# A change to a kernel

A Trainium2 kernel in raw Bass. Each change is traced through the code before it is run; then its result is given, and at the end why.

## The inputs

From the reference program:

~~~python
D_MODEL = 2048
BATCH = 1
SEQ = 256
DEPTH = 1
DEC_BATCH = 8
DEC_SEQ = 1
PAST_LEN = 2048
PAGE_SIZE = 128
POOL_WINDOWS = (2, 4, 8, 16)
POOL_GROUPS = 4
POOL_DIM = D_MODEL
POOL_GC = POOL_DIM // POOL_GROUPS
POOL_BUF = 15
D_INNER = 2 * D_MODEL
SSD_HEAD_DIM = 64
SSD_HEADS = D_INNER // SSD_HEAD_DIM
SSD_GROUPS = 8
SSD_HPG = SSD_HEADS // SSD_GROUPS
D_STATE = 128
CONV_WIDTH = 4
CONV_DIM = D_INNER + 2 * SSD_GROUPS * D_STATE
SSD_CHUNK = 128
N_MEM = 256
MEM_HEADS = 4
MEM_HEAD_DIM = 128
MEM_DIM = MEM_HEADS * MEM_HEAD_DIM
D_FF = -(-8 * D_MODEL // (3 * 256)) * 256
IN_DIM = POOL_DIM + D_INNER + CONV_DIM + SSD_HEADS + 2 * D_MODEL
SPLIT_1 = POOL_DIM
SPLIT_2 = SPLIT_1 + D_INNER
SPLIT_3 = SPLIT_2 + CONV_DIM
SPLIT_4 = SPLIT_3 + SSD_HEADS
SPLIT_5 = SPLIT_4 + D_MODEL
ALPHA = (2 * DEPTH) ** 0.25
BETA = (8 * DEPTH) ** -0.25
LN_EPS = 1e-5
RMS_EPS = 1e-5
kernel_name = 'hybrid_pool_ssd_memory_decoder_step'
~~~

The reference program's inputs, by name, type and shape:

~~~text
x_prompt: float32 [1, 256, 2048]
x_sample: float32 [8, 1, 2048]
mem_prompt: float32 [1, 256, 2048]
state_ssd: float32 [1, 8, 64, 64, 128]
state_conv: float32 [1, 8, 3, 6144]
state_pool: float32 [1, 8, 15, 2048]
cache_mem_k: float32 [1, 8, 256, 4, 128]
cache_mem_v: float32 [1, 8, 256, 4, 128]
w_in: float32 [1, 2048, 16448]
w_pool: float32 [1, 4, 512, 512]
pool_scale: float32 [1, 2048]
w_pool_br: float32 [1, 2048, 2048]
conv_w: float32 [1, 4, 6144]
conv_b: float32 [1, 6144]
dt_bias: float32 [1, 64]
a_log: float32 [1, 64]
d_skip: float32 [1, 64]
ssd_norm_w: float32 [1, 4096]
w_ssd_br: float32 [1, 4096, 2048]
w_out: float32 [1, 2048, 2048]
ln_mix_g: float32 [1, 2048]
ln_mix_b: float32 [1, 2048]
w_mq: float32 [1, 2048, 512]
w_mk: float32 [1, 2048, 512]
w_mv: float32 [1, 2048, 512]
w_mo: float32 [1, 512, 2048]
ln_mem_g: float32 [1, 2048]
ln_mem_b: float32 [1, 2048]
w_ffn_gate: float32 [1, 2048, 5632]
w_ffn_up: float32 [1, 2048, 5632]
w_ffn_down: float32 [1, 5632, 2048]
ln_ffn_g: float32 [1, 2048]
ln_ffn_b: float32 [1, 2048]
~~~

## The kernel

This version passes the check below. Parts that the changes do not touch are left out, as marked.

~~~python
from contextlib import ExitStack, contextmanager
import math
import numpy as np
import concourse.bass as bass
from concourse import mybir
F32 = mybir.dt.float32
F32R = mybir.dt.float32r
ALU = mybir.AluOpType
ACT = mybir.ActivationFunctionType
AX_X = mybir.AxisListType.X
P = 128
D_MODEL = 2048
SEQ = 256
NSAMP = 8
T = SEQ + NSAMP
KT = D_MODEL // P
WINDOWS = (2, 4, 8, 16)
POOL_HIST = 15
GROUPS = 8
HPG = 8
HEADS = 64
D_INNER = 4096
# ... lines 23 to 25 left out
CT = CONV_DIM // P
CPG = CT // GROUPS
XPG = 4
YT = D_INNER // P
N_MEM = 256
MH = 4
MHD = 128
# ... lines 33 to 38 left out
RING = 4
# ... lines 40 to 44 left out
VEC_AT, _at = {}, 0
for _name, _n in VECS:
    VEC_AT[_name] = _at
    _at += _n
NVEC = _at
# ... lines 50 to 57 left out
U_Q = 2 * 4
U_MO = 8
U_F1 = (FT // 2) * 8
# ... lines 61 to 67 stand in the diff
class Tally:
    def __init__(self):
        self.base, self.k, self.per, self.reg = 0, 0, 0, None
    def add(self, n=1):
        self.k += n
        return self.now()
    def now(self, less=0):
        v = self.base + self.k - less
        return v if self.reg is None else self.reg * self.per + v
# ... lines 77 to 81 left out
def rounds(eng, n, tallies, per):
    with eng.Fori(0, n) as i:
        frozen = {}
        for name, p in per.items():
            t = tallies[name]
            t.base, t.k, t.per, t.reg = t.base + t.k, 0, p, i
        for name, t in tallies.items():
            if name not in per:
                frozen[name] = t.k
        yield i
        for name, p in per.items():
            assert tallies[name].k == p, (name, tallies[name].k, p)
        for name, t in tallies.items():
            assert name in per or t.k == frozen.get(name, 0), (name, t.k)
    for name, p in per.items():
        t = tallies[name]
        t.base, t.k, t.reg = t.base + n * p, 0, None
# ... lines 99 to 106 left out
def plan_pooling():
# ... lines 108 to 113 left out
    events, block, unit, item = [], 0, 0, 0
    for kind, i in order:
        e = Event(kind, i, block, unit, item)
        block, unit, item = block + len(e.blocks), e.end, item + e.tiles
# ... lines 118 to 126 left out
EVENTS, READ = plan_pooling()
def flat(ap):
    return ap.rearrange("p a b -> p (a b)")
def build(nc, a, o):
    ctx = ExitStack()
    with ctx:
        def sem(name):
            return ctx.enter_context(nc.semaphore(name))
# ... lines 135 to 149 left out
        resid = alloc(ctx, "resid", [P, KT, T])
        ident = alloc(ctx, "ident", [P, P])
        ones = alloc(ctx, "ones", [P, P])
        vec = alloc(ctx, "vec", [P, NVEC])
        rc = alloc(ctx, "rc", [P, 4, 16])
        phs = alloc(ctx, "phs", [P, KT, NSAMP])
        eps = alloc(ctx, "eps", [P, 2])
        total = alloc(ctx, "total", [P, T])
        dtxc = alloc(ctx, "dtxc", [P, GROUPS * NSAMP, XPG])
        decc = alloc(ctx, "decc", [P, GROUPS * NSAMP, XPG])
# ... lines 160 to 164 left out
        M = [ctx.enter_context(nc.psum_tensor(f"M{j}", [P, 512], F32)) for j in range(4)]
# ... lines 166 to 169 left out
        yH, yL = overlay(0, yH=([P, YT, T], F32R), yL=([P, YT, T], F32R))
        (zs, cumbc, xdt, BT, CTt, cbm, cmask, E, MM, Btok, bcs, R, cacc, dttok, ncum, wtok, dts, chist) = overlay(
# ... lines 172 to 175 left out
            wtok=([P, 2, HEADS],), dts=([P, YT, 2 * NSAMP],), chist=([P, CT, NSAMP],))
        SG = GROUPS * NSAMP
        KEEP = YB + (2 * KT * T + 4 * T + KT * 23 + 2 * T) * 4
        xsamp, zsamp, bcp, tails = overlay(
            KEEP, xsamp=([P, SG, XPG],), zsamp=([P, SG, XPG],), bcp=([P, SG],), tails=([P, CT, 11],))
        CS, prod = overlay(KEEP + (2 * XPG + 1) * SG * 4, CS=([P, SG, XPG],), prod=([P, XPG, P],))
        sqs = flat(prod[:, 0:2, :]).rearrange("p (s i) -> p s i", i=XPG)
        srstd = prod[:, 2, 0:SG]
        rstd = E[:, 0, 0:SEQ]
        xs = resid[:, 0:XPG, :]
        yg = resid[:, XPG:2 * XPG, :]
        wdt, hist, hpool, S, dAtok, pcol, pxs, ctmp = overlay(
            0, wdt=([P, KT, HEADS],), hist=([P, CT, NSAMP * 3],), hpool=([P, KT, NSAMP, POOL_HIST],),
            S=([HEADS, 8, T],), dAtok=([P, 2, HEADS],), pcol=([HEADS, 4],), pxs=([HEADS, 2 * NSAMP],),
            ctmp=([P, CT, NSAMP],))
        mixH, mixL, tmp, utail, sgA = overlay(
            YB, mixH=([P, KT, T], F32R), mixL=([P, KT, T], F32R), tmp=([P, 4, T],), utail=([P, KT, 23],),
            sgA=([P, 2, T],))
        UT = POOL_HIST + T
        V = flat(resid[:, :, :])[:, XPG * T:XPG * T + 4 * UT].rearrange("p (l j t) -> p l j t", l=2, j=2)
        U_AT = XPG * T + 4 * UT
        U = flat(resid[:, :, :])[:, U_AT:U_AT + 4 * UT].rearrange("p (r j t) -> p r j t", r=2, j=2)
        FST_AT = U_AT + 4 * UT
        fst = flat(resid[:, :, :])[:, FST_AT:FST_AT + XPG * P]
# ... lines 200 to 207 stand in the diff
            memraw=([P, 2, 4 * N_MEM],), PT=([P, 2, 512],), ssT=([P, 2, 32],),
            sP=([32, N_MEM],), sPT=([P, 2, 32],), smx=([P, 9],), snm=([P, 9],), srs=([P, 9],), sri=([P, 9],))
# ... lines 210 to 221 left out
        scr_bc = nc.dram_tensor("scr_bc", (GROUPS * NSAMP, P), F32, kind="Internal").ap()
        scr_cc = nc.dram_tensor("scr_cc", (GROUPS * NSAMP, P), F32, kind="Internal").ap()
        landed = [sem(f"landed{k}") for k in range(RING)]
        hi_ready, lo_ready, used = sem("hi_ready"), sem("lo_ready"), sem("used")
# ... lines 226 to 232 stand in the diff
            "y3_ready yh_ready yl_ready cum_in bc_out st_in0 st_in1 st_out0 st_out1 fst_out "
            "uraw pool_f mix_hi mix_lo wp_ready sgm br_read res_ready "
# ... lines 235 to 237 left out
            "h_read h_hi h_lo outs").split()}
# ... lines 239 to 256 left out
        def _(pe):
# ... lines 258 to 266 left out
            def unit(plan):
                u = t["unit"]
                assert u.base % RING == 0 and (u.reg is None or u.per % RING == 0)
                slot = u.k % RING
# ... lines 271 to 345 left out
            def rms():
                pe.wait_ge(s["sq_sum"], t["sq"].add())
                pe.matmul(M[0][:, 0:SEQ], ones[:, :], zs[:, 0, 0:SEQ], start=True, stop=True).then_inc(s["rms_ps"], 1)
# ... lines 349 to 364 left out
            bc_units(SETS[0], before=lambda q: pe.wait_ge(s["x_lo"], q // 4 + 2))
# ... lines 366 to 368 left out
            with rounds(pe, GROUPS - 1, t, dict(unit=U_BCX + U_Z, raw=6, xbc=6, xdt=2, m=8, btok=1, xw=1, sq=1,
                                                z=4, fst=1, sd=1)):
# ... lines 371 to 376 stand in the diff
                    if k >= 4:
                        kind, count = READ[k - 4]
# ... lines 379 to 382 left out
                if e.kind == "in":
                    if e.i < 2:
                        pe.wait_ge(s["z_ready"], t["z"].add(2))
                    if e.i == 2:
                        pe.wait_ge(s["fst_ready"], t["fst"].add())
                    if e.i == 3:
                        pe.wait_ge(s["sd_ready"], t["sd"].add())
                    block_units(xH, xL, KT, sets[0])
                    if e.i == 0:
                        state()
                    if e.i == 1:
                        rms()
                else:
                    pe.wait_ge(s["mix_lo"], e.needs)
                    for b in range(2):
                        unit([(kk * BLK + j * P, mixH[:, e.tile + kk, :], mixL[:, e.tile + kk, :], sets[b][j][:, 0:T],
                               kk == 0, kk == 3) for kk in range(4) for j in range(2)])
            def branch(H, L, kts, between=None, ready=None):
                pe.wait_ge(s["sgm"], START["sgm"] + t["sgm"].now())
                block_units(xH, xL, KT, SETS[0], between=between)
                pe.wait_ge(s["br_read"], START["br_read"] + t["br_read"].now())
                pe.wait_ge(s["mix_lo"], 2 * KT)
                if ready:
                    ready()
                block_units(H, L, kts, SETS[1])
# ... lines 408 to 416 stand in the diff
            pe.wait_ge(s["wp_ready"], 12)
# ... lines 418 to 425 stand in the diff
            def project(H, L, kts, pairs=4, first=0, before=None):
                with rounds(pe, pairs, t, dict(unit=2 * kts // 4 * (4 // pairs), res=16 // pairs)):
                    for b in range(8 // pairs):
                        pe.wait_ge(s["res_ready"], t["res"].now() + START["res_ready"] - 2)
                        block_units(H, L, kts, SETS[first + b % 2], before=before)
                        t["res"].add(2)
            def ln_sum():
                pe.wait_ge(s["sum_ready"], t["sum"].add())
                pe.wait_ge(s["res_ready"], t["res"].now() + START["res_ready"])
# ... lines 435 to 447 left out
            pe.wait_ge(s["sgm"], START["sgm"] + t["sgm"].now())
            pe.wait_ge(s["br_read"], START["br_read"] + t["br_read"].now())
# ... lines 450 to 452 left out
            X = G[1][0]
# ... lines 454 to 499 left out
            def values(b, out, between=None):
                for q in range(4):
                    slot = t["unit"].k % RING
# ... lines 503 to 571 left out
        def _(act):
            t = Tallies()
            def step(ins):
                ins.then_inc(act_step, 1)
                act.wait_ge(act_step, t["step"].add())
            def split(n):
                u = t["unit"]
                assert u.base % RING == 0 and (u.reg is None or u.per % RING == 0)
                for _ in range(n):
                    slot = u.k % RING
                    lap = u.base // RING + u.k // RING + 1
                    if u.reg is not None:
                        lap = u.reg * (u.per // RING) + lap
                    act.wait_ge(landed[slot], lap * 16)
                    act.wait_ge(used, u.add())
                    act.activation(whi[:, slot, :], raw[:, slot, :], ACT.Copy).then_inc(hi_ready, 1)
# ... lines 588 to 621 left out
            def group(last=False):
# ... lines 623 to 660 left out
                for i in range(XPG):
                    act.wait_ge(s["y3_ready"], t["y3"].add())
                    yt = t["g"].now() * XPG + i
                    dst = yH[:, yt:yt + 1, 0:SEQ] if isinstance(yt, int) else yH[:, bass.ds(yt, 1), 0:SEQ]
# ... lines 665 to 678 left out
            act.wait_ge(s["dt_u"], 1)
            act.activation(S[:, 6, :], S[:, 5, :], ACT.Ln).then_inc(s["dt_ln"], 1)
            silus(DESTS[0])
            split(1)
            act.wait_ge(s["dt_ready"], 1)
# ... lines 684 to 688 left out
            act.wait_ge(s["w_sum"], 1)
# ... lines 690 to 696 left out
            def high(e):
                for j in range(e.tiles):
# ... lines 699 to 702 left out
                    act.activation(mixH[:, e.tile + j, :], tmp[:, (e.item + j) % 4, :], ACT.Copy).then_inc(s["mix_hi"], 1)
            t["pu"].k = SPLIT_IN_SSD
            pooled = None
            for e in EVENTS:
                n = e.ahead - t["pu"].k
                t["pu"].add(n)
                if e.kind == "in":
# ... lines 710 to 718 left out
                    if e.i == 0:
                        act.wait_ge(s["tails_out"], 16)
                        act.wait_ge(s["fst_free"], GROUPS + 1)
                else:
                    split(n)
                    t["done"].add(2)
                if pooled:
                    high(pooled)
# ... lines 727 to 738 stand in the diff
                    act.activation(sgA[:, j, :], SETS[0][j][:, 0:T], ACT.Sigmoid).then_inc(s["sgm"], 1)
                t["br"].add(2)
            def merge():
                split(8)
                t["done"].add(8)
                i = t["mf"].now()
                for j in range(2):
                    act.wait_ge(s["br_read"], START["br_read"] + t["br"].now(1 - j))
                    act.activation(flat(mixH[:, bass.ds(i + j, 1), :]), tmp[:, j, :], ACT.Copy)\
                       .then_inc(s["mix_hi"], 1)
                t["mf"].add(2)
            with rounds(act, 8, t, dict(unit=8, done=8, br=2)):
# ... lines 751 to 763 stand in the diff
                merge()
            for b in range(8):
                if b % 2:
                    c = b // 2
                    act.wait_ge(s[f"mem_in{c % 2}"], 16 * (c // 2) + 16)
                    act.activation(flat(memH[:, 4 * c:4 * c + 4, :]), memraw[:, c % 2, :], ACT.Copy)\
# ... lines 770 to 772 left out
            def ln_stats(sqb, meanb, splits=0):
                act.wait_ge(s["ln_sum"], t["ln"].add())
                act.activation(meanb[:, :], M[0][:, 0:T], ACT.Copy, scale=1.0 / D_MODEL).then_inc(s["mean_ready"], 1)
# ... lines 776 to 788 left out
            def ln_high(c):
                act.wait_ge(s["xn_ready"], t["xn"].add())
                act.activation(flat(xH[:, 4 * c:4 * c + 4, :]), flat(resid[:, 4 * c:4 * c + 4, :]), ACT.Copy)\
                   .then_inc(s["x_hi"], 1)
            def keys(b):
                finished(4)
                for j in range(2):
                    act.activation(KTm[:, 2 * b + j, :], SETS[b][j][:, 0:N_MEM], ACT.Copy).then_inc(s["kt_ready"], 1)
# ... lines 797 to 801 left out
            def queries(b):
                finished(4)
                for j in range(2):
                    act.activation(qT[:, 2 * b + j, :], SETS[2 + b][j][:, 0:T], ACT.Copy).then_inc(s["q_ready"], 1)
# ... lines 806 to 821 left out
            def exps(h):
                act.wait_ge(s["mx_ready"], h + 1)
                for b in range(2):
                    n = 2 * h + b
                    act.activation(Pe[:, n, :], M[h][:, b * N_MEM:b * N_MEM + N_MEM], ACT.Exp, bias=snm[:, n:n + 1],
                                   scale=MHD ** -0.5, accum_out=srs[:, n:n + 1]).then_inc(s["p_ready"], 1)
# ... lines 828 to 834 left out
            act.activation(sP[:, :], G[1][0][0:32, 64:64 + N_MEM], ACT.Exp, bias=snm[0:32, 8:9],
                           scale=MHD ** -0.5, accum_out=srs[0:32, 8:9]).then_inc(s["sp_exp"], 1)
# ... lines 837 to 905 left out
        def _(dve):
            t = Tallies()
            def step(ins):
                ins.then_inc(dve_step, 1)
                dve.wait_ge(dve_step, t["step"].add())
            def mark(ins):
                ins.then_inc(dve_step, 1)
                return t["step"].add()
            def after(count):
                dve.wait_ge(dve_step, count)
            def split(n):
                u = t["unit"]
                for _ in range(n):
                    slot = u.k % RING
                    dve.wait_ge(hi_ready, u.add())
                    dve.tensor_tensor(wlo[:, slot, :], raw[:, slot, :], whi[:, slot, :].bitcast(F32), ALU.subtract)\
                       .then_inc(lo_ready, 1)
# ... lines 923 to 936 left out
            def conv_block():
# ... lines 938 to 953 left out
                for k in range(CONV_W - 1):
                    for j in range(2):
                        if k:
                            after(marks[j])
                        ins = dve.scalar_tensor_tensor(out=cacc[:, j, 0:SEQ], in0=R[:, j, k:k + SEQ], scalar=w(k, j),
# ... lines 959 to 966 left out
            for k in range(CONV_W - 1):
                dst = chist if k == 0 else ctmp
# ... lines 969 to 977 left out
            dve.tensor_scalar(S[:, 2, :], M[0][0:HEADS, 0:T], pcol[:, 0:1], None, ALU.add).then_inc(s["dt_z"], 1)
# ... lines 979 to 982 left out
            dve.tensor_scalar(S[:, 5, :], S[:, 4, :], 1.0, None, ALU.add).then_inc(s["dt_u"], 1)
            dve.wait_ge(s["dt_u"], 1)
# ... lines 985 to 988 left out
            dve.wait_ge(s["dt_ln"], 1)
# ... lines 990 to 996 left out
            dve.tensor_scalar(S[:, 0, :], S[:, 7, :], pcol[:, 3:4], None, ALU.mult).then_inc(s["dt_ready"], 1)
# ... lines 998 to 1000 left out
            dve.wait_ge(s["dA_tok_ps"], 1)
            dve.tensor_copy(flat(dAtok[:, :, :]), M[1][:, 0:2 * HEADS]).then_inc(s["dA_tok"], 1)
            dve.tensor_copy(flat(dttok[:, :, :]), M[1][:, P:P + 2 * HEADS]).then_inc(s["dA_tok"], 1)
            split(2)
            dve.wait_ge(s["cum_ps"], 1)
            dve.tensor_copy(S[:, 1, 0:SEQ], M[0][0:HEADS, 0:SEQ]).then_inc(s["cum_sb"], 1)
            split(2)
            dve.wait_ge(s["cumt_ps"], 1)
            step(dve.tensor_scalar(flat(ncum[:, :, :]), M[1][:, 256:256 + 2 * HEADS], -1.0, None, ALU.mult))
            dve.tensor_tensor(wtok[:, 0, :], ncum[:, 0, :], M[0][:, 384:384 + HEADS], ALU.add)
            dve.tensor_tensor(wtok[:, 1, :], ncum[:, 1, :], M[0][:, 384:384 + HEADS], ALU.add).then_inc(s["w_sum"], 1)
            finished(4)
            conv_block()
            def heads(h0, parts=(0, 1)):
                if 0 in parts:
                    exponents(h0)
                if 1 in parts:
                    for h in (h0, h0 + 1):
                        m = t["m"]
                        if h >= 3:
                            dve.wait_ge(s["y_done"], m.now(2))
                        dve.wait_ge(s["e_ready"], m.add())
                        dve.tensor_tensor(MM[:, h % 3, :], E[:, h % 2, :], cbm[:, :], ALU.mult).then_inc(s["m_ready"], 1)
            def exponents(h0):
                if h0 == 0:
                    dve.wait_ge(s["cum_in"], t["cum"].add() * 16)
                for h in (h0, h0 + 1):
                    if h >= 2:
                        dve.wait_ge(s["m_ready"], t["m"].now(1 - h % 2))
                    hc = t["g"].now() * HPG + h
                    n = [ncum[:, b, hc:hc + 1] if isinstance(hc, int) else ncum[:, b, bass.ds(hc, 1)] for b in range(2)]
                    dve.tensor_scalar(E[:, h % 2, 0:SEQ], cumbc[:, h, :], n[0], 0.0, ALU.add, ALU.min)
                    dve.tensor_scalar(E[:, h % 2, SEQ:384], cumbc[:, h, P:SEQ], n[1], 0.0, ALU.add, ALU.min)\
                       .then_inc(s["seg_ready"], 1)
            def group(last=False):
                gh = t["g"].now() * HPG
                gx = t["g"].now() * XPG
                per_head = (lambda x, b: x[:, b, gh:gh + HPG]) if isinstance(gh, int) else (
                    lambda x, b: x[:, b, bass.ds(gh, HPG)])
                split(2)
                exponents(0)
                dve.wait_ge(s["xtok_ps"], t["xtok"].add())
                gb = t["g"].now() * NSAMP
                own = (lambda x: x[:, gb:gb + NSAMP]) if isinstance(gb, int) else (lambda x: x[:, bass.ds(gb, NSAMP)])
                dve.tensor_tensor(own(bcp), BT[:, SEQ:T], CTt[:, SEQ:T], ALU.mult).then_inc(s["bcp_ready"], 1)
                for b in range(2):
                    dve.tensor_tensor(xdt[:, b, :].rearrange("p (h c) -> p h c", h=HPG),
                                      M[b][:, :].rearrange("p (h c) -> p h c", h=HPG),
                                      per_head(dttok, b).rearrange("p (h o) -> p h o", o=1).to_broadcast([P, HPG, 64]),
                                      ALU.mult).then_inc(s["xdt_ready"], 1)
# ... lines 1051 to 1061 left out
                dve.wait_ge(s["y_done"], t["m"].now())
                for b in range(2):
                    ins = dve.tensor_tensor(xdt[:, b, :].rearrange("p (h c) -> p h c", h=HPG),
# ... lines 1065 to 1073 left out
                for i in range(XPG):
                    split(1)
                    if i < 2:
                        for k in (2 * i, 2 * i + 1):
                            ins = dve.scalar_tensor_tensor(out=yg[:, k, 0:SEQ], in0=xs[:, k, 0:SEQ],
                                                           scalar=vcol("d_skip", gx + k),
                                                           in1=M[k // 2][:, (k % 2) * SEQ:(k % 2) * SEQ + SEQ],
                                                           op0=ALU.mult, op1=ALU.add)
                            if k == 3:
                                yd = mark(ins)
                    if i == 2:
                        dve.wait_ge(s["z_ready"], t["z"].add(XPG))
                        dve.tensor_copy(rows(zsamp), zs[:, :, SEQ:T])
                        after(yd)
                        for k in range(XPG):
                            dve.tensor_tensor(yg[:, k, 0:SEQ], yg[:, k, 0:SEQ], zs[:, k, 0:SEQ], ALU.mult)\
                               .then_inc(s["y2_ready"], 1)
                for k in (1, 3):
                    dve.wait_ge(s["sq_ready"], t["sq"].add(2))
                    sq_pair = mark(dve.tensor_tensor(zs[:, k - 1, 0:SEQ], zs[:, k - 1, 0:SEQ], zs[:, k, 0:SEQ], ALU.add))
                if not last:
                    t["done"].add(4)
                    conv_block()
                after(sq_pair)
# ... lines 1098 to 1107 left out
                for i in range(XPG):
                    dve.scalar_tensor_tensor(out=yg[:, i, 0:SEQ], in0=yg[:, i, 0:SEQ], scalar=vcol("norm_w", gx + i),
                                             in1=rstd, op0=ALU.mult, op1=ALU.mult).then_inc(s["y3_ready"], 1)
# ... lines 1111 to 1123 left out
            dve.tensor_copy(decc[:, :, :].rearrange("p (g b) i -> p g i b", g=GROUPS),
                            dts[:, :, NSAMP:2 * NSAMP].rearrange("p (g i) b -> p g i b", g=GROUPS))
            with rounds(dve, GROUPS - 1, t, dict(unit=20, done=20, raw=6, m=8, g=1, xtok=1, cb=1,
                                                 z=4, sd=1, yh=4, cum=1, sq=4, step=STEPS)):
                group()
            group(last=True)
            dve.wait_ge(s["tails_out"], 16)
# ... lines 1131 to 1136 stand in the diff
                    dve.tensor_tensor(mixL[:, e.tile + j, :], tmp[:, (e.item + j) % 4, :],
                                      mixH[:, e.tile + j, :].bitcast(F32), ALU.subtract).then_inc(s["mix_lo"], 1)
# ... lines 1139 to 1174 left out
            for e in EVENTS:
# ... lines 1176 to 1189 left out
                else:
                    dve.wait_ge(used, t["done"].now() + RING)
                    for j in range(4):
# ... lines 1193 to 1218 stand in the diff
                for j in range(2):
# ... lines 1220 to 1238 stand in the diff
                   .then_inc(s["sy_ready"], 1)
                step(dve.tensor_tensor(by_group(CS), by_group(CS), per_tile("norm_w"), ALU.mult))
                dve.wait_ge(s["ssd_ready"], 1)
                step(dve.reciprocal(srstd, srstd))
                dve.tensor_tensor(CS[:, :, :], CS[:, :, :], per_sample(srstd), ALU.mult).then_inc(s["sy_ready"], 1)
            def samples_low():
                dve.wait_ge(s["syh_ready"], 1)
                dve.tensor_tensor(yL[:, :, SEQ:T].rearrange("p (g i) b -> p g i b", g=GROUPS),
                                  CS[:, :, :].rearrange("p (g b) i -> p g i b", g=GROUPS),
                                  yH[:, :, SEQ:T].rearrange("p (g i) b -> p g i b", g=GROUPS).bitcast(F32), ALU.subtract)\
                   .then_inc(s["syl_ready"], 1)
            def merge():
                i = t["mh"].now()
                dve.wait_ge(s["sgm"], START["sgm"] + t["sg"].add(2))
                finished(12)
                for j in range(2):
                    r = flat(resid[:, bass.ds(i + j, 1), :])
                    step(dve.tensor_tensor(tmp[:, j, :], SETS[1][j][:, 0:T], sgA[:, j, :], ALU.mult))
                    dve.tensor_tensor(tmp[:, j, :], tmp[:, j, :], r, ALU.add).then_inc(s["br_read"], 1)
                    t["br"].add()
                for j in range(2):
                    dve.wait_ge(s["mix_hi"], t["mh"].add() + 2 * KT)
# ... lines 1261 to 1269 stand in the diff
            merge()
            with rounds(dve, 7, t, dict(unit=12, done=12, sg=2, br=2, step=2, mh=2)):
                split(12)
                merge()
            def residual(b, units, first=0, sets=2, parts=False):
                finished(units)
                marks = []
                for j in range(2):
                    k = 2 * b + j
                    x = xH[:, k, :].bitcast(F32) if parts else resid[:, k, :]
                    ins = dve.scalar_tensor_tensor(out=resid[:, k, :], in0=x, scalar=ALPHA,
# ... lines 1281 to 1285 left out
                for j in range(2):
                    k = 2 * b + j
                    if parts:
                        after(marks[j])
                        dve.scalar_tensor_tensor(out=resid[:, k, :], in0=xL[:, k, :].bitcast(F32), scalar=ALPHA,
                                                 in1=resid[:, k, :], op0=ALU.mult, op1=ALU.add).then_inc(s["res_ready"], 1)
# ... lines 1292 to 1294 left out
                for j in range(1 if b == 0 else 0, 2):
                    dve.wait_ge(s["res_ready"], t["rr"].now(1 - j) + START["res_ready"])
                    if b or j == 0:
                        after(t["step"].now())
                    ins = dve.tensor_tensor(total[:, :], total[:, :] if b else resid[:, 0, :], resid[:, 2 * b + j, :], ALU.add)
# ... lines 1300 to 1387 left out
            def states(r, c):
                dve.wait_ge(s[f"st_in{c}"], t[f"s_in{c}"].add() * 16)
                for b in range(2):
                    dve.wait_ge(s["out_ready"], t["out"].add())
                    for i in range(XPG):
                        col = decc[:, bass.ds(r * 4 + (2 * c + b), 1), i:i + 1].rearrange("p a b -> p (a b)")
                        ins = dve.scalar_tensor_tensor(out=st[:, c, b, i, :], in0=st[:, c, b, i, :], scalar=col,
                                                       in1=outer[:, b, i, :], op0=ALU.mult, op1=ALU.add)
                    ins.then_inc(s["st_done"], 1)
            for n, with_states in ((16, True), (FT // 2 - 16, False)):
                extra = dict(out=4, s_in0=1, s_in1=1) if with_states else {}
                with rounds(dve, n, t, dict(unit=8, done=8, sg=2, h=2, **extra)) as r:
# ... lines 1400 to 1411 left out
                    for j in range(2):
                        dve.wait_ge(s["h_hi"], START["h_hi"] + t["h"].add())
# ... lines 1414 to 1423 left out
        def _(pool):
# ... lines 1425 to 1430 left out
            for dst, src in misc:
                pool.dma_start(dst, src).then_inc(in_misc, 16)
            pool.dma_start(o["pass_conv"], a["state_conv"][:, 1:CONV_W - 1, :]).then_inc(s["outs"], 16)
            pool.dma_start(o["pass_pool"], a["state_pool"][:, 1:POOL_HIST, :]).then_inc(s["outs"], 16)
            pool.wait_ge(s["cum_sb"], 1)
# ... lines 1436 to 1443 left out
            def alone(semaphore, count):
                pool.wait_ge(semaphore, count)
                pool.sem_inc(s["pool_past"], 1)
            with rounds(pool, GROUPS, t, {}) as g:
                alone(s["seg_ready"], g * HPG + START["seg_ready"])
                pool.dma_start(flat(cumbc[:, :, :]), scr_cum[bass.ds(g * HPG, HPG), :].rearrange(
                    "(o h) l -> o (h l)", o=1).to_broadcast([P, HPG * SEQ])).then_inc(s["cum_in"], 16)
                alone(s["bc_rows"], g + 1)
                pool.dma_start(scr_bc[bass.ds(g * NSAMP, NSAMP), :], bcs[:, 0:P]).then_inc(s["bc_out"], 16)
                pool.dma_start(scr_cc[bass.ds(g * NSAMP, NSAMP), :], bcs[:, P:2 * P]).then_inc(s["bc_out"], 16)
                alone(s["fst_ready"], g + 1)
                pool.dma_start(o["new_ssd_p"][bass.ds(g, 1)].rearrange("g p c -> (g p) c"), fst[:, :])\
                    .then_inc(s["fst_out"], 16)
                alone(s["bc_out"], g * 32 + 32)
                alone(s["fst_out"], g * 16 + 16)
                pool.sem_inc(s["fst_free"], 1)
            pool.wait_ge(s["conv_done"], CT)
# ... lines 1461 to 1480 stand in the diff
                    pool.wait_ge(s["mem_lo"], c - 1)
                pool.dma_start(memraw[:, c % 2, :], a["memT"][:, c * 4 * N_MEM:(c + 1) * 4 * N_MEM])\
                    .then_inc(s[f"mem_in{c % 2}"], 16)
            pool.wait_ge(s["ln_sum"], 1)
            pool.wait_ge(s["outs"], 48)
            HALF = 2 * NSAMP * N_MEM
            for half in range(2):
                pool.dma_start(kc[:, 2 * half:2 * half + 2].rearrange("p h b m -> p (h b m)"),
                               a["kc"][:, half * HALF:(half + 1) * HALF]).then_inc(s[f"kc_in{half}"], 16)
            for half in range(2):
                pool.wait_ge(s["ss_ps"], 2 * half + 2)
                pool.dma_start(vc[:, 2 * half:2 * half + 2].rearrange("p h b m d -> p (h b m d)"),
                               a["vc"][:, half * HALF:(half + 1) * HALF]).then_inc(s[f"vc_in{half}"], 16)
            pool.wait_ge(s["kt_ready"], MH)
            pool.dma_start(o["mem_k"], flat(KTm[:, :, :])).then_inc(s["kv_out"], 16)
            pool.wait_ge(s["vn_ready"], 4)
            pool.dma_start(o["mem_v"], flat(Vn[:, :, :])).then_inc(s["kv_out"], 16)
            pool.wait_ge(s["x_lo"], 12)
            def load_pair(r, c):
# ... lines 1500 to 1502 left out
                pool.dma_start(bcb[:, c, :], scr_bc[bass.ds(r * 4 + 2 * c, 2), :].rearrange(
                    "(o b) n -> o (b n)", o=1).to_broadcast([P, 2 * P])).then_inc(s[f"b_in{c}"], 16)
# ... lines 1505 to 1515 left out
            for c in range(2):
                pool.wait_ge(s["st_done"], 15 * 4 + 2 * c + 2 + START["st_done"])
                store_pair(15, c)
            for c in range(4):
                pool.wait_ge(s["xn_ready"], 8 + c + 1)
                pool.dma_start(o["yT"][:, c * 4 * T:(c + 1) * 4 * T], flat(resid[:, 4 * c:4 * c + 4, :]))\
                    .then_inc(s["outs"], 16)
            pool.wait_ge(s["outs"], 16 * 7)
            pool.wait_ge(s["scr_out"], 32)
            pool.wait_ge(s["bc_out"], 32 * GROUPS)
# ... lines 1526 to 1550 left out
def kernel(**inputs):
# ... lines 1552 to 1579 left out
    d_skip = np.repeat(x["d_skip"][0], 64).reshape(YT, P).T
# ... lines 1581 to 1607 left out
    outs = {
# ... lines 1609 to 1613 left out
    ins = {n: nc.dram_tensor(f"in_{n}", v.shape, mybir.dt.from_np(v.dtype), kind="ExternalInput").ap() for n, v in arrays.items()}
# ... lines 1615 to 1621 left out
    utail = r["utail"].reshape(P, KT, 23).transpose(2, 1, 0).reshape(23, D_MODEL)
# ... lines 1623 to 1631 left out
~~~

## The check

Each version is built for the chip and then run in the instruction-level simulator with its race detector on. The run must end, and the outputs must be finite and agree with the reference within bounds. A version can fail by a data race, a semaphore race, a deadlock, NaN or inf, wrong values, a read of memory that it has not written, or a refusal by the build. The simulator fills memory that was never written with NaN and refuses most reads of bytes that still belong to an earlier tile.

## Change 1, to the kernel above

~~~diff
--- before.py
+++ after.py
@@ -61,7 +61,7 @@
 U_F2 = 8 * (FT // 4)
 N_MISC = 9
 START = {"sgm": 1, "br_read": 1, "h_read": 1, "h_hi": 1, "seg_ready": 1, "res_ready": 3,
-         "fst_free": 1, "st_done": 3, "ss_used": 1}
+         "fst_free": 1, "st_done": 3}
 STEPS = 23
 SPLIT_IN_SSD = 14
 N_UNITS = GROUPS * (U_BCX + U_Z) + U_UP + U_POOL + U_BRA + U_BRB + U_OUT + U_MEM + U_Q + U_MO + U_F1 + U_F2
@@ -200,8 +200,9 @@
         assert U_AT >= 2 * XPG * T and FST_AT + XPG * P <= KT * T
         sS = [tmp[:, 0:2, :].rearrange("p a b -> p (a b)")[:, 0:XPG * P],
               tmp[:, 2:4, :].rearrange("p a b -> p (a b)")[:, 0:XPG * P],
-              resid[:, KT - 2:KT, :].rearrange("p a b -> p (a b)")[:, 0:XPG * P]]
-        sC = [total[:, q * P:q * P + P] for q in range(2)]
+              resid[:, KT - 2:KT, :].rearrange("p a b -> p (a b)")[:, 0:XPG * P],
+              resid[:, KT - 4:KT - 2, :].rearrange("p a b -> p (a b)")[:, 0:XPG * P]]
+        sC = [total[:, 0:P], total[:, P:2 * P], flat(utail[:, :, :])[:, 0:P], flat(utail[:, :, :])[:, P:2 * P]]
         sq, KTm, Vn, mean, lrstd, memH, memL, memraw, PT, ssT, sP, sPT, smx, snm, srs, sri = overlay(
             0, sq=([P, 2, 4 * T],), KTm=([P, MH, N_MEM],), Vn=([P, 2, MEM_DIM],), mean=([P, T],),
             lrstd=([P, T],), memH=([P, KT, N_MEM], F32R), memL=([P, KT, N_MEM], F32R),
@@ -226,7 +227,7 @@
         in_x, in_misc = [sem(f"in_x{c}") for c in range(4)], sem("in_misc")
         act_step, dve_step = sem("act_step"), sem("dve_step")
         s = {n: sem(n) for n in (
-            "fst_free bcp_ready ss_in0 ss_in1 ss_in2 sc_in0 sc_in1 ss_used bc_ps ssq_ready ssq_ps ssd_ready sy_ready syh_ready syl_ready b_in0 b_in1 pool_past seg_ready w_sum y2_ready kv_out tails_out x_hi x_lo dt_psum dt_z dt_exp dt_u dt_ln dt_ready dA_tok_ps dA_tok cum_ps cum_sb cumt_ps "
+            "fst_free bcp_ready ss_in0 ss_in1 ss_in2 ss_in3 sc_in0 sc_in1 sc_in2 sc_in3 ss_used bc_ps ssq_ready ssq_ps ssd_ready sy_ready syh_ready syl_ready b_in0 b_in1 pool_past seg_ready w_sum y2_ready kv_out tails_out x_hi x_lo dt_psum dt_z dt_exp dt_u dt_ln dt_ready dA_tok_ps dA_tok cum_ps cum_sb cumt_ps "
             "pre_exp pre_done scr_out dts_in ones_set "
             "raw_ready conv_done xbc_ready xtok_ps btok_ps btok_sb bc_rows cb_ps xdt_ready e_ready m_ready "
             "y_done xw_ready st_ps fst_ready z_ready out_ready st_done sq_ready sq_sum rms_ps sd_ready "
@@ -371,6 +372,8 @@
                 z_blocks()
                 bcx_blocks()
             z_blocks()
+            pe.wait_ge(s["bcp_ready"], GROUPS)
+            pe.matmul(M[3][:, 384:384 + SG], ones[:, :], bcp[:, :], start=True, stop=True).then_inc(s["bc_ps"], 1)
             for e in EVENTS:
                 sets = [SETS[k % 4] for k in e.blocks]
                 for k in e.blocks:
@@ -408,9 +411,10 @@
                 t["sgm"].add(2)
                 t["br_read"].add(2)
             def sample_squares(q):
-                if q == 2:
+                if q == 0:
                     pe.wait_ge(s["ssq_ready"], 1)
-                    pe.matmul(M[0][:, 0:XPG * SG], ones[:, :], sqs.rearrange("p s i -> p (s i)"), start=True, stop=True)                        .then_inc(s["ssq_ps"], 1)
+                    pe.matmul(M[0][:, 0:XPG * SG], ones[:, :], sqs.rearrange("p s i -> p (s i)"), start=True, stop=True)\
+                        .then_inc(s["ssq_ps"], 1)
             def y_complete():
                 pe.wait_ge(s["yl_ready"], YT)
                 pe.wait_ge(s["syl_ready"], 1)
@@ -418,8 +422,6 @@
             with rounds(pe, 8, t, dict(unit=8, sgm=2, br_read=2)):
                 branch(mixH, mixL, KT)
             pe.wait_ge(s["wp_ready"], KT)
-            pe.wait_ge(s["bcp_ready"], GROUPS)
-            pe.matmul(M[1][:, 0:SG], ones[:, :], bcp[:, :], start=True, stop=True).then_inc(s["bc_ps"], 1)
             branch(yH, yL, YT, between=sample_squares, ready=y_complete)
             with rounds(pe, 7, t, dict(unit=12, sgm=2, br_read=2)):
                 branch(yH, yL, YT)
@@ -727,12 +729,17 @@
                 pooled = e if e.kind == "in" else None
                 if e.kind == "proj":
                     high(e)
-            def gate(samples=False):
-                split(2 if samples else 4)
-                if samples:
-                    act.wait_ge(s["sy_ready"], 1)
-                    act.activation(sqs, CS[:, :, :], ACT.Square).then_inc(s["ssq_ready"], 1)
-                    split(2)
+            def sample_norm():
+                act.wait_ge(s["ssq_ps"], 1)
+                act.wait_ge(s["sy_ready"], 2)
+                act.activation(srstd, srstd, ACT.Sqrt, scale=1.0 / (XPG * P), bias=eps[:, 0:1]).then_inc(s["ssd_ready"], 1)
+                act.wait_ge(s["sy_ready"], 3)
+                act.activation(yH[:, :, SEQ:T].rearrange("p (g i) b -> p g i b", g=GROUPS),
+                               CS[:, :, :].rearrange("p (g b) i -> p g i b", g=GROUPS), ACT.Copy).then_inc(s["syh_ready"], 1)
+            def gate(norm=None):
+                split(4)
+                if norm:
+                    norm()
                 finished(4)
                 act.wait_ge(s["br_read"], START["br_read"] + t["br"].now())
                 for j in range(2):
@@ -751,13 +758,9 @@
                 gate()
                 split(4)
                 t["done"].add(4)
-            gate(samples=True)
-            act.wait_ge(s["ssq_ps"], 1)
-            act.wait_ge(s["sy_ready"], 2)
-            act.activation(srstd, srstd, ACT.Sqrt, scale=1.0 / (XPG * P), bias=eps[:, 0:1]).then_inc(s["ssd_ready"], 1)
-            act.wait_ge(s["sy_ready"], 3)
-            act.activation(yH[:, :, SEQ:T].rearrange("p (g i) b -> p g i b", g=GROUPS),
-                           CS[:, :, :].rearrange("p (g b) i -> p g i b", g=GROUPS), ACT.Copy).then_inc(s["syh_ready"], 1)
+            act.wait_ge(s["sy_ready"], 1)
+            act.activation(sqs, CS[:, :, :], ACT.Square).then_inc(s["ssq_ready"], 1)
+            gate(norm=sample_norm)
             merge()
             with rounds(act, 7, t, dict(unit=12, done=12, br=2, mf=2)):
                 gate()
@@ -1131,6 +1134,18 @@
             dve.wait_ge(s["yl_ready"], YT)
             last = dve.memset(U[:, :, :, 0:POOL_HIST], 0.0)
             step(last)
+            def per_tile(name):
+                at = VEC_AT[name]
+                return vec[:, at:at + YT].rearrange("p (g o i) -> p g o i", o=1, i=XPG).to_broadcast([P, GROUPS, NSAMP, XPG])
+            def by_group(x):
+                return x[:, :, :].rearrange("p (g b) i -> p g b i", g=GROUPS)
+            def per_sample(x):
+                return x.rearrange("p (s o) -> p s o", o=1).to_broadcast([P, SG, XPG])
+            dve.wait_ge(s["bc_ps"], 1)
+            base = mark(dve.tensor_tensor(by_group(xsamp), by_group(xsamp), per_tile("d_skip"), ALU.mult))
+            step(dve.tensor_tensor(CS[:, :, :], dtxc[:, :, :], per_sample(M[3][:, 384:384 + SG]), ALU.mult))
+            after(base)
+            step(dve.tensor_tensor(xsamp[:, :, :], xsamp[:, :, :], CS[:, :, :], ALU.add))
             def low(e):
                 for j in range(e.tiles):
                     dve.wait_ge(s["mix_hi"], e.item + j + 1)
@@ -1193,26 +1208,19 @@
                         dve.tensor_scalar(tmp[:, (e.item + j) % 4, :], SETS[e.blocks[j // 2] % 4][j % 2][:, 0:T],
                                           vcol("pool_scale", e.tile + j), None, ALU.mult).then_inc(s["wp_ready"], 1)
                     low(e)
-            def readout(u):
-                dve.wait_ge(s[f"ss_in{u % 3}"], t[f"ssi{u % 3}"].add() * 16)
-                dve.wait_ge(s[f"sc_in{u % 2}"], t[f"sci{u % 2}"].add() * 16)
-                dve.wait_ge(s["ss_used"], START["ss_used"] + t["row"].now())
-                done = mark(dve.tensor_tensor(prod[:, :, :], sS[u % 3].rearrange("p (i n) -> p i n", i=XPG),
-                                              sC[u % 2].rearrange("p (o n) -> p o n", o=1).to_broadcast([P, XPG, P]), ALU.mult))
+            def readout(u, slot):
+                dve.wait_ge(s[f"ss_in{slot}"], t[f"ssi{slot}"].add() * 16)
+                dve.wait_ge(s[f"sc_in{u % 4}"], t[f"sci{u % 4}"].add() * 16)
+                after(t["step"].now())
+                dve.tensor_tensor(prod[:, :, :], sS[slot].rearrange("p (i n) -> p i n", i=XPG),
+                                  sC[u % 4].rearrange("p (o n) -> p o n", o=1).to_broadcast([P, XPG, P]), ALU.mult)\
+                   .then_inc(s["ss_used"], 1)
                 split(1)
-                after(done)
-                dve.tensor_reduce(flat(CS[:, bass.ds(t["row"].add() - 1, 1), :]), prod[:, :, :], AX_X, ALU.add)\
-                   .then_inc(s["ss_used"], 1)
-            def per_tile(name):
-                at = VEC_AT[name]
-                return vec[:, at:at + YT].rearrange("p (g o i) -> p g o i", o=1, i=XPG).to_broadcast([P, GROUPS, NSAMP, XPG])
-            def by_group(x):
-                return x[:, :, :].rearrange("p (g b) i -> p g b i", g=GROUPS)
-            def per_sample(x):
-                return x.rearrange("p (s o) -> p s o", o=1).to_broadcast([P, SG, XPG])
-            with rounds(dve, 8, t, dict(unit=8, done=8, sg=2, br=2, step=8, row=8, ssi0=3, ssi1=3, ssi2=2, sci0=4, sci1=4)):
-                for u in range(8):
-                    readout(u)
+                row = t["row"].now()
+                dst = CS[:, row:row + 1, :] if isinstance(row, int) else CS[:, bass.ds(row, 1), :]
+                dve.wait_ge(s["ss_used"], t["row"].add())
+                mark(dve.tensor_reduce(flat(dst), prod[:, :, :], AX_X, ALU.add))
+            def gated():
                 i = t["br"].now()
                 dve.wait_ge(s["sgm"], START["sgm"] + t["sg"].add(2))
                 finished(8)
@@ -1220,19 +1228,18 @@
                     dve.tensor_tensor(flat(resid[:, bass.ds(i + j, 1), :]), SETS[1][j][:, 0:T], sgA[:, j, :], ALU.mult)\
                        .then_inc(s["br_read"], 1)
                     t["br"].add()
-            def samples_y():
-                dve.wait_ge(s["bc_ps"], 1)
-                dve.wait_ge(s["ss_used"], SG + START["ss_used"])
-                a_ = mark(dve.tensor_tensor(by_group(xsamp), by_group(xsamp), per_tile("d_skip"), ALU.mult))
-                b_ = mark(dve.tensor_tensor(CS[:, :, :], CS[:, :, :], decc[:, :, :], ALU.mult))
-                after(a_)
-                c_ = mark(dve.tensor_tensor(prod[:, 0:2, :].rearrange("p a b -> p (a b)").rearrange("p (s i) -> p s i", i=XPG),
-                                            dtxc[:, :, :], per_sample(M[1][:, 0:SG]), ALU.mult))
-                after(b_)
-                d_ = mark(dve.tensor_tensor(CS[:, :, :], CS[:, :, :], xsamp[:, :, :], ALU.add))
-                after(d_)
-                step(dve.tensor_tensor(CS[:, :, :], CS[:, :, :], sqs, ALU.add))
-                dve.tensor_tensor(CS[:, :, :], CS[:, :, :], zsamp[:, :, :], ALU.mult).then_inc(s["sy_ready"], 1)
+            with rounds(dve, GROUPS - 1, t, dict(unit=8, done=8, sg=2, br=2, step=8, row=8, **{f"ssi{k}": 2 for k in range(4)},
+                                                 **{f"sci{k}": 2 for k in range(4)})):
+                for u in range(NSAMP):
+                    readout(u, u % 4)
+                gated()
+            for u in range(NSAMP):
+                readout(u, u % 3)
+            after(t["step"].now())
+            step(dve.tensor_tensor(CS[:, :, :], CS[:, :, :], decc[:, :, :], ALU.mult))
+            step(dve.tensor_tensor(CS[:, :, :], CS[:, :, :], xsamp[:, :, :], ALU.add))
+            dve.tensor_tensor(CS[:, :, :], CS[:, :, :], zsamp[:, :, :], ALU.mult).then_inc(s["sy_ready"], 1)
+            gated()
             def samples_mean():
                 dve.wait_ge(s["ssq_ps"], 1)
                 dve.tensor_reduce(srstd, M[0][:, 0:XPG * SG].rearrange("p (s i) -> p s i", i=XPG), AX_X, ALU.add)\
@@ -1261,9 +1268,7 @@
                     m = lambda x: flat(x[:, bass.ds(i + j, 1), :])
                     dve.tensor_tensor(m(mixL), tmp[:, j, :], m(mixH).bitcast(F32), ALU.subtract)\
                        .then_inc(s["mix_lo"], 1)
-            split(1)
-            samples_y()
-            split(3)
+            split(4)
             samples_mean()
             samples_low()
             split(8)
@@ -1461,20 +1466,25 @@
             pool.dma_start(o["tails"], flat(tails[:, :, :])).then_inc(s["tails_out"], 16)
             pool.wait_ge(s["pool_f"], KT)
             pool.dma_start(o["utail"], flat(utail[:, :, :])).then_inc(s["outs"], 16)
-            def load_sample(row, pair, half, u):
-                pool.dma_start(sS[u % 3], a["state_ssd"][bass.ds(pair, 1), :, half * XPG * P:(half + 1) * XPG * P]
-                               .rearrange("g p c -> (g p) c")).then_inc(s[f"ss_in{u % 3}"], 16)
-                pool.dma_start(sC[u % 2], scr_cc[bass.ds(row, 1), :].to_broadcast([P, P])).then_inc(s[f"sc_in{u % 2}"], 16)
+            def load_sample(row, pair, u, slot):
+                pool.dma_start(sS[slot], a["state_ssd"][bass.ds(pair, 1), :, u % 2 * XPG * P:(u % 2 + 1) * XPG * P]
+                               .rearrange("g p c -> (g p) c")).then_inc(s[f"ss_in{slot}"], 16)
+                pool.dma_start(sC[u % 4], scr_cc[bass.ds(row, 1), :].to_broadcast([P, P])).then_inc(s[f"sc_in{u % 4}"], 16)
             pool.wait_ge(s["mix_lo"], 2 * KT)
-            for u in range(2):
-                load_sample(u, u // 2, u % 2, u)
-            with rounds(pool, GROUPS - 1, t, {}) as g:
-                for u in range(2, NSAMP + 2):
-                    alone(s["ss_used"], g * NSAMP + (u - 1 + START["ss_used"]))
-                    load_sample(g * NSAMP + u, g * 4 + u // 2, u % 2, u % NSAMP)
-            for u in range(2, NSAMP):
-                pool.wait_ge(s["ss_used"], (GROUPS - 1) * NSAMP + u - 1 + START["ss_used"])
-                load_sample((GROUPS - 1) * NSAMP + u, (GROUPS - 1) * 4 + u // 2, u % 2, u)
+            pool.wait_ge(s["outs"], 48)
+            for u in range(4):
+                load_sample(u, u // 2, u, u)
+            with rounds(pool, GROUPS - 2, t, {}) as g:
+                for u in range(4, NSAMP + 4):
+                    alone(s["ss_used"], g * NSAMP + (u - 3))
+                    load_sample(g * NSAMP + u, g * 4 + u // 2, u % NSAMP, u % 4)
+            done, last = (GROUPS - 2) * NSAMP, (GROUPS - 1) * NSAMP
+            for u in range(4, NSAMP):
+                pool.wait_ge(s["ss_used"], done + u - 3)
+                load_sample(done + u, (GROUPS - 2) * 4 + u // 2, u, u % 4)
+            for u in range(NSAMP):
+                pool.wait_ge(s["ss_used"], last + max(u - 2, u % 3 - 3))
+                load_sample(last + u, (GROUPS - 1) * 4 + u // 2, u, u % 3)
             pool.wait_ge(s["mix_lo"], 3 * KT)
             for c in range(4):
                 if c >= 2:
~~~

### Trace

1. Hunks in order.
- `START` loses `ss_used`.
- `sS` gains slot 3 in `resid[:, KT - 4:KT - 2, :]`; `sC` gains slots 2 and 3 in `utail`.
- Three semaphores are added: `ss_in3`, `sc_in2`, `sc_in3`.
- PE: the bcp column sum moves from `M[1][:, 0:SG]`, after branch A, to `M[3][:, 384:384 + SG]`, before the pooling events.
- PE: `sample_squares` runs at `q == 0` instead of 2.
- ACT: `Square` comes before `gate`; the root and the `yH` copy move into `sample_norm`.
- DVE: the d_skip and bc terms move ahead of EVENTS, using `xsamp`, `CS`, `dtxc`, `M[3]`.
- DVE: `readout` takes a slot, and `ss_used` rises at the multiply; 7 rounds plus one unrolled group.
- DVE: `split(1)`, `samples_y`, `split(3)` become `split(4)`.
- Pool: four-deep loads, the last group three-deep, after `outs` 48.

2. Pool load counts. Row r sits in slot r % 4 up to row 55, and its multiply brings `ss_used` to r+1. Pool's loop waits `g * NSAMP + (u - 3)` before loading row 8g+u, whose slot held row 8g+u-4. For g=0, u=4 the wait is 1, after row 0; for g=3, u=9 it is 30, after row 29; for g=5, u=11 it is 48, after row 47. The next rows 52..55 wait 49..52, after rows 48..51. Each count matches for both `sS` and `sC`.

3. Last group, `last` = 56. Row 56 waits 54 (slot 0 held row 52, needs 53). Row 57 waits 55 (needs 54). Row 58 waits 56 (slot 2 held row 54). Row 59 waits 57 (slot 0 held row 56, needs 57; `sC[3]` held row 55, needs 56). Row 63 waits 61 (slot 1 held row 60, needs 61). All are enough. DVE uses `u % 3` there too, so the completion counts agree: 14 per slot in the rounds, then 3, 3, 2 on slots 0..2.

4. Can slot 3 be overwritten by `gated`? Round g writes `resid` tiles 2g and 2g+1. Tiles 12 and 13 are written in round 6, after that round's eight readouts. Row 55 is the last use of slot 3, and `dve.wait_ge(s["ss_used"], t["row"].add())` precedes `gated`. Slot 2 (tiles 14, 15) is written only by the final `gated`, after row 63. Closed.

5. What lay under slot 3? UT is 279, U covers floats 2172..3288, fst 3288..3800, and slot 3 covers 3168..3680. Pool waits `s["mix_lo"], 2 * KT`, which ends the pooling data path, and it waited `fst_out` itself. The utail columns 0..255 lie inside 368 and are loaded only after `outs` 48, which includes the utail store. Closed.

6. `prod` and `CS` hazards. Each readout begins with `after(t["step"].now())`, so the previous reduce is finished before `prod` is rewritten. One mark per readout gives step=8 per round, and row=8 matches. The early write of `CS` covers the start of `tails` (256 of 528 floats); `dve.wait_ge(s["tails_out"], 16)` stands before it. Closed.

7. Sample norm cycle. DVE raises `sy_ready` to 1 before its final `gated`; ACT squares, then splits four units; PE at q=0 waits `ssq_ready`, which needs no further unit. DVE `split(4)` needs only ACT's four. Then `ssq_ps`, mean, root, scale, `yH` copy and low part follow in order, and `y_complete` waits `syl_ready`. No cycle. The `Square` into `sqs` follows all reduces through `sy_ready`.

8. The arithmetic: d_skip·x plus dtxc·bc, added to state·C·decc, then times z. The same sum is formed as before, and the multiply by `per_sample(M[3]...)` has one PSUM input, so its operands are legal.

9. Who else uses bank M[3] between the bc matmul and its DVE read? The allocation of SETS is left out. PSUM has eight banks. The events rotate through `SETS[k % 4]`, each with two outputs of 264 fp32 columns. Two such outputs do not fit one bank of 512, so four distinct sets need all eight banks, and the four M banks must be among them. `e.i == 2` waits `fst_ready` and `e.i == 3` waits `sd_ready`, which fits sets 2 and 3 being the M banks. `rms` puts its sum in M[0] and is freed by `sd_ready`, so M[0] fits set 3, and M[3] is likely in set 2.

10. When does DVE read the bc result? The line `dve.wait_ge(s["yl_ready"], YT)` stands before it. That needs the last group's y, hence `sd_ready`, hence `rms()`, which PE issues after event 1. PE then goes straight on to event 2, and there the printed wait is `fst_ready` only. Nothing printed makes PE wait for DVE's multiply out of M[3].

11. Does weight supply order them? `SPLIT_IN_SSD = 14` says that fourteen event units are split before the events loop. A block takes four units, so blocks 0, 1, 2 and half of block 3 can run without DVE reaching the events loop. Splitting unit 13 implies that PE finished unit 9, by the four-slot ring; units 10 and 11 of block 2, and 12 and 13 of block 3, stay unordered with the read. Whether M[3] is in set 2 or in set 3, PE may write columns 0..263 of it while DVE reads columns 384..447.

12. Do disjoint columns save it? The Trainium skill, in "PSUM — Partial Sum Buffer", says that different engines collide on a bank and quadrant even at disjoint columns, with wrong reads. The data in the columns would survive a `start=True`, which clears bits only. The bank access remains unordered. The former place, M[1] during branch work on sets 0 and 1, had no such neighbour.

13. Could `state()` also overwrite the result? It runs after event 0, before the DVE read, and its product fills 512 columns (`fst`). Its bank is left out; if it were M[3], columns 384..447 would be lost before the read. That would again be an unordered pair on M[3].

14. Weighing. The load ring, the aliases and the norm handshakes close. The open place is M[3]: a result parked across event blocks with no wait from the reader back to PE. The bank map is inferred, and a detector that goes by bytes would let disjoint columns pass. The forecast is a data race on PSUM bank M[3], with moderate confidence.

Verdict before the run: it fails with a data race (chance of passing: 42 in 100).

### Result

The version failed with a data race.

~~~text
PsumBankConflict: PSUM bank conflict (core 0): DVE READ(M3) and the earlier PE WRITE(M3) both use PSUM bank 7, partitions 0-31, and nothing orders them: the earlier instruction is PE instruction #4467 and engine DVE is only synchronized with PE instructions through #4419.
Prior Instruction I-1654 :  PE Matmult out=[dt.float32@M3_set:[[512, 128], [1, 264]]] in=[dt.float32r@sb_xH_set+3960:[[4224, 128], [1, 264]], dt.float32r@sb_wlo_set+3968:[[4096, 128], [1, 128]]] start_tensor_calc=False stop_tensor_calc=True tile_size=(128, 128) tile_position=(0, 0)  update:S[used]++1
Current Instruction I-8912 : DVE TensorTensor out=[dt.float32@sb_CS_set:[[256, 128], [1, 256]]] in=[dt.float32@sb_dtxc_set:[[256, 128], [1, 256]], dt.float32@M3_set+384:[[512, 128], [1, 64], [0, 4]]] op=AluOpType.mult  update:S[dve_step]++1
~~~

## Trying a fix

Step 11 found it: DVE I-8912 reads `M[3]` columns 384..447, ordered after PE only through #4419; PE #4467 writes columns 0..263 of that bank. The product needs an event-free bank: `M[1]` after branch A, with the product taken after the last readout.

~~~diff
--- before.py
+++ after.py
@@ -373,6 +373,4 @@
                 bcx_blocks()
             z_blocks()
-            pe.wait_ge(s["bcp_ready"], GROUPS)
-            pe.matmul(M[3][:, 384:384 + SG], ones[:, :], bcp[:, :], start=True, stop=True).then_inc(s["bc_ps"], 1)
             for e in EVENTS:
                 sets = [SETS[k % 4] for k in e.blocks]
@@ -423,4 +421,6 @@
                 branch(mixH, mixL, KT)
             pe.wait_ge(s["wp_ready"], KT)
+            pe.wait_ge(s["bcp_ready"], GROUPS)
+            pe.matmul(M[1][:, 0:SG], ones[:, :], bcp[:, :], start=True, stop=True).then_inc(s["bc_ps"], 1)
             branch(yH, yL, YT, between=sample_squares, ready=y_complete)
             with rounds(pe, 7, t, dict(unit=12, sgm=2, br_read=2)):
@@ -1142,9 +1142,5 @@
             def per_sample(x):
                 return x.rearrange("p (s o) -> p s o", o=1).to_broadcast([P, SG, XPG])
-            dve.wait_ge(s["bc_ps"], 1)
-            base = mark(dve.tensor_tensor(by_group(xsamp), by_group(xsamp), per_tile("d_skip"), ALU.mult))
-            step(dve.tensor_tensor(CS[:, :, :], dtxc[:, :, :], per_sample(M[3][:, 384:384 + SG]), ALU.mult))
-            after(base)
-            step(dve.tensor_tensor(xsamp[:, :, :], xsamp[:, :, :], CS[:, :, :], ALU.add))
+            step(dve.tensor_tensor(by_group(xsamp), by_group(xsamp), per_tile("d_skip"), ALU.mult))
             def low(e):
                 for j in range(e.tiles):
@@ -1239,4 +1235,7 @@
             step(dve.tensor_tensor(CS[:, :, :], CS[:, :, :], decc[:, :, :], ALU.mult))
             step(dve.tensor_tensor(CS[:, :, :], CS[:, :, :], xsamp[:, :, :], ALU.add))
+            dve.wait_ge(s["bc_ps"], 1)
+            step(dve.tensor_tensor(sqs, dtxc[:, :, :], per_sample(M[1][:, 0:SG]), ALU.mult))
+            step(dve.tensor_tensor(CS[:, :, :], CS[:, :, :], sqs, ALU.add))
             dve.tensor_tensor(CS[:, :, :], CS[:, :, :], zsamp[:, :, :], ALU.mult).then_inc(s["sy_ready"], 1)
             gated()
~~~

The sum returns to the bank and PE position of the passing version, and DVE reads it before `sy_ready`, which leads to PE's next sample matmul. By then the eight last readouts have split all units of branch A, so waiting for `bc_ps` closes no cycle. `sqs` is free after the last reduce and is read before ACT's `Square`. The remaining risk is a fault in the deeper load ring that the first message hid. Chance of passing: 85 in 100.

The patched version passed the check.

The run confirms the patched version, though not on a chip. The patch cures the fault: DVE now reads `M[1]` before raising `sy_ready`, and PE's later sample matmul waits through `ssq_ready`. It gives up part of the change: the column sum and the `dtxc` product return to after branch A and after the readouts. The `d_skip` product stays early. The results of `state()` and `rms()` are also left across an event, but there PE waits for `fst_ready` before event 2 and for `sd_ready` before event 3. That the branch blocks on `SETS[0]` and `SETS[1]` leave `M[1]` alone rests on the left-out `SETS` and on the run.

## Why change 1 failed

The deciding rule is the bank: the Trainium skill's PSUM page says that two engines collide on one bank and quadrant even at disjoint columns. Before the change the sum was written after branch A and `wp_ready`, when no event block remained to write its bank.

A chip would be harmed if the accesses overlapped in time: by that page `PSUM_COLLISION` is raised and colliding reads mostly return wrong data. No chip run is shown.

The trace in hindsight. Steps 10 to 12 decided it: no wait from DVE's read back to PE, and the bank rule makes disjoint columns no defence. The load counts of steps 2 and 3 recount correctly (14 per slot, then 3, 3, 2).

Step 9 rested on the left-out `SETS`; the message confirms that a block's second output goes to `M[3]`. Step 14's doubt about a detector going by bytes is settled: the check goes by bank.

Step 13's doubt about `state()`, whose bank is left out, stays open: the patched version no longer keeps the sum in `M[3]`, so its pass does not test it. The step's last sentence is false, though: by step 10 DVE's read waits for `rms()`, which PE issues after `state()`, so a write by `state()` to `M[3]` would be ordered before the read and would give wrong values, not an unordered pair.

To carry over. When a matmul result is moved earlier and left in a PSUM bank, find each later access by an engine other than the reader to any column of that bank in the same quadrants, and the wait that keeps it apart from the read. A TensorE write to the result's own columns must also wait until the reader has finished.
